# A change to a kernel

A Trainium2 kernel in raw Bass. Each change is traced through the code before it is run; then its result is given, and at the end why.

## The inputs

From the reference program:

~~~python
D_MODEL = 1024
BATCH = 1
SEQ = 256
DEPTH = 1
N_HEADS_DIL = 6
N_HEADS_MOBA = 6
N_HEADS_MEM = 4
N_HEADS_MIX = N_HEADS_DIL + N_HEADS_MOBA + N_HEADS_MEM
HEAD_DIM = D_MODEL // N_HEADS_MIX
W_DIL = N_HEADS_DIL * HEAD_DIM
W_MOBA = N_HEADS_MOBA * HEAD_DIM
W_MEM = N_HEADS_MEM * HEAD_DIM
MIX_WIDTH = W_DIL + W_MOBA + W_MEM
IN_WIDTH = 3 * W_DIL + 3 * W_MOBA + W_MEM
DIL_CONFIGS = ((128, 1), (512, 4), (2048, 16))
BAND_BLOCK = 128
MOBA_BLOCK = 256
MOBA_TOPK = 3
MOBA_QBLOCK = 128
MEM_LEN = 256
PEER_HEADS = 8
PEER_NKEYS = 128
PEER_EXPERTS = PEER_NKEYS * PEER_NKEYS
PEER_TOPK = 16
PEER_DKEY = 256
PEER_CHUNK = 128
RMS_EPS = 1e-6
NEG_INF = -1e30
DEPTH_2 = 2
CHUNK = 64
Q_BLOCK = 128
EPS = 1e-6
HEAD_DIM_2 = 64
FOX_HEADS = 8
FOX_W = FOX_HEADS * HEAD_DIM_2
SB_HEADS = 8
SB_W = SB_HEADS * HEAD_DIM_2
MLA_HEADS = 8
MLA_Q_RANK = 384
MLA_KV_RANK = 256
MLA_NOPE = 64
MLA_ROPE = 32
MLA_V = 64
MLA_W = MLA_HEADS * MLA_V
ROPE_BASE = 10000.0
N_BRANCH = 3
def setup_inputs(seed=0):
    out = dict(first_inputs(seed))
    for name, value in second_inputs(seed + 1).items():
        if name != "x":
            out[name + "_2"] = value
    return out
def setup_inputs(seed=0):
    import zlib
    import numpy as np
    out = dict(_drawn_inputs(seed))
    spreads = {}
    factors = {'qg_dil': 4.753,
     'kg_dil': 4.646,
     'qg_moba': 3.911,
     'kg_moba': 4.167,
     'qg_mem': 4.331,
     'kg_mem': 3.908,
     'g_memtok': 3.229,
     'og_dil': 3.725,
     'og_moba': 3.534,
     'og_mem': 4.26,
     'g_ffn': 2.944,
     'g_mix_2': 2.832,
     'b_ada_2': 5.403,
     'g_mla_q_2': 8.0,
     'w_mla_uq_2': 2.874,
     'g_mla_kv_2': 8.0}
    for name, (base, spread) in spreads.items():
        noise = np.random.default_rng([zlib.crc32(name.encode()), seed]).standard_normal(out[name].shape)
        drawn = base * np.exp(spread * noise) if base else spread * noise
        out[name] = jnp.asarray(drawn.astype(out[name].dtype))
    for name, factor in factors.items():
        out[name] = (out[name] * factor).astype(out[name].dtype)
    return out
~~~

## The kernel

This version passes the check below. Parts that the changes do not touch are left out, as marked.

~~~python
import math
from contextlib import ExitStack
import numpy as np
import concourse.bass as bass
from concourse import mybir
F32 = mybir.dt.float32
F32R = mybir.dt.float32r
U32 = mybir.dt.uint32
I32 = mybir.dt.int32
ALU = mybir.AluOpType
ACT = mybir.ActivationFunctionType
AX_X = mybir.AxisListType.X
P = 128
D = 1024
DC = D // P
S = 256
# ... lines 17 to 25 left out
RING = 6
W_IN_QK, W_IN_V, MEM_K, MEM_V, W_OUT1, PEER_Q = 14, 8, 2, 2, 8, 16
# ... lines 28 to 33 left out
S_QK = 0
# ... lines 35 to 39 left out
S_PQ = S_OUT1 + W_OUT1
S_PEER = S_PQ + PEER_Q
S_LAYER = S_PEER + PEER_SLOTS
PQ_PLAIN = 2
PQ_HALVES = 2 * (PEER_Q - PQ_PLAIN)
PEER_HALVES = PQ_HALVES + 2 * PEER_SLOTS
L_QL, L_KVL, L_F, L_KR, L_FQK, L_FV, L_SQK, L_SV, L_UQ, L_UK, L_UV, L_GATE, L_WO, L_OUT, L_FFN, L_SLOTS = (
# ... lines 47 to 58 left out
T_QK, T_MEM, T_V, T_MEM_V, T_VM, T_PQ, T_KEYS, T_LAYER = (
# ... lines 60 to 70 left out
LT_QL, LT_KVL, LT_FKR, LT_FQK, LT_FV, LT_SQK, LT_SV, LT_UQ, LT_UK, LT_UV, LT_GATE, L_TILES = (
    int(x) for x in np.cumsum([0, 3, 2, 1, 8, 2, 8, 2, 8, 4, 2, 24]))
assert L_TILES % 2 == 0
W_MIX, W_FFN, L_WIDE = 0, 1, 2
# ... lines 75 to 146 left out
V_GMIX, V_GMEM, V_GQK, V_OG, V_GFFN, V_C, V_GFIN, V_B2, V_LAYER = (
# ... lines 148 to 150 left out
VN = V_LAYER + NLAYER * VL_COLS
def build(nc, stream, consts, early, vecs, x_in, mem_in, keys_in, pos_in, cond_in, sel_in, ada_in, out):
    with ExitStack() as ctx:
        def sb(name, shape, dt=F32):
            return ctx.enter_context(nc.sbuf_tensor(name, shape, dt))
        def sem(name):
            return ctx.enter_context(nc.semaphore(name))
        ring = sb("ring", [P, RING, 1024])
        xT_at = nc.sbuf_base
        xT = sb("xT", [P, DC, S])
        uT_at = nc.sbuf_base
        uT = sb("uT", [P, DC, S])
        cst = sb("cst", [P, C_KEEP])
        vec = sb("vec", [P, VN])
# ... lines 165 to 167 left out
        cond = sb("cond", [P, D])
# ... lines 169 to 181 left out
        roots = sb("roots", [P, 2, 512])
        root, rstd = roots[:, 0, :], roots[:, 1, :]
        act2 = sb("act2", [P, 2, S])
        wgt2 = sb("wgt2", [P, 2, S])
        sums_sb = nc.alloc_sbuf_tensor_at("token_sums", [P, 4, 512], F32, offset=sums_at)
        assert nc.sbuf_base - sums_at == 4 * 4 * 512
# ... lines 188 to 190 left out
        class Cut:
            def __init__(self):
                self.at = 0
            def __call__(self, *shape):
# ... lines 195 to 197 left out
                assert self.at <= NKEY * S
# ... lines 199 to 209 left out
        memT = cut(DC, S)
        bias = cut(12, 384)
        qk = cut(16, S)
        pairsq = cut(8, 512)
        v_dil = cut(2, 384)
        v_moba = cut(2, 384)
# ... lines 216 to 221 stand in the diff
        qry = cut(16, S)
        keysT = cut(16, 128)
# ... lines 224 to 228 left out
        assert cut.at <= query_end
# ... lines 230 to 241 left out
        assert cut.at <= NKEY * S
# ... lines 243 to 247 left out
        x_kept = nc.dram_tensor("x_kept", (P, DC, S), F32, kind="Internal").ap()
        cond_kept = nc.dram_tensor("cond_kept", (P, D), F32, kind="Internal").ap()
        acts_kept = nc.dram_tensor("acts_kept", (P, AHEAD - KEPT, S), F32, kind="Internal").ap()
        BACK = 8
        assert (AHEAD - KEPT) % BACK == 0 and AHEAD - KEPT <= KEPT
# ... lines 253 to 295 left out
        assert 2 * DC * FW <= 24 * S
# ... lines 297 to 301 left out
        token_root = sb("token_root", [P, 2])
# ... lines 303 to 305 left out
        bank = [ctx.enter_context(nc.psum_tensor(f"bank{i}", [P, 512], F32)) for i in range(8)]
# ... lines 307 to 310 left out
        loaded = [sem(f"slot{i}_loaded") for i in range(RING)]
        slot_begun = sem("slot_begun")
        x_loaded = [sem(f"x{i}_loaded") for i in range(4)]
# ... lines 314 to 322 left out
        bias_ready = sem("bias_ready")
        x_sq = sem("input_squared_chunk_ready")
# ... lines 325 to 330 stand in the diff
        mem_normed = sem("mem_normed")
        og_sq = sem("head_pair_squared")
        og_sum = sem("group_square_sums_ready")
        og_root = sem("group_root_ready")
        og_chunk = sem("group_normed_chunk_ready")
        p_sq = sem("mixed_squared_chunk_ready")
# ... lines 337 to 342 stand in the diff
        pnorm_ready = sem("pair_normed")
        tile_full = sem("tile_full")
        tile_out = sem("tile_evicted")
# ... lines 346 to 355 left out
        mix_taken = sem("mix_taken")
# ... lines 357 to 371 left out
        phi_chunk = sem("mixed_normed_high_chunk_ready")
        plo_chunk = sem("mixed_normed_low_chunk_ready")
# ... lines 374 to 382 stand in the diff
        acts_back = [sem(f"acts{g}_back") for g in range((AHEAD - KEPT) // BACK)]
        ada_early_loaded = [sem(f"ada_early{i}_loaded") for i in range(8)]
# ... lines 385 to 391 stand in the diff
        y_step = sem("expert_sum_step")
        y_bank = sem("last_expert_sum_bank_done")
# ... lines 394 to 409 left out
        row_ready = sem("inverse_rows_ready")
# ... lines 411 to 460 left out
        def _(sp):
            for k in range(4):
                sp.dma_start(xT[:, 2 * k:2 * k + 2, :], x_in[:, 2 * k:2 * k + 2, :]).then_inc(x_loaded[k], 16)
            for s in range(2):
                sp.dma_start(ring[:, s, :], stream[s]).then_inc(loaded[s], 16)
            sp.dma_start(memT, mem_in).then_inc(mem_loaded, 16)
            for s in range(2, RING):
                sp.dma_start(ring[:, s, :], stream[s]).then_inc(loaded[s], 16)
            sp.dma_start(erl, early).then_inc(early_loaded, 16)
            sp.dma_start(cst[:, 512:C_KEEP], consts[:, 512:C_KEEP]).then_inc(cst_loaded, 16)
            sp.dma_start(cond[:, :], cond_in).then_inc(cond_loaded, 16)
            sp.dma_start(pos_i[:, :], pos_in).then_inc(pos_loaded, 16)
            nfirst = (S_PEER // RING) - 1
            for n in range(RING, 5 * RING):
                sp.wait_ge(slot_begun, n + 2 - RING)
                row = FIRST_ROWS[n] if n < S_OUT1 else n
                sp.dma_start(ring[:, n % RING, :], stream[row]).then_inc(loaded[n % RING], 16)
            with sp.Fori(5, 1 + nfirst) as it:
                for s in range(RING):
                    sp.wait_ge(slot_begun, it * RING + (s + 2 - RING))
# ... lines 481 to 489 stand in the diff
            def row_of(n):
                if n < S_PEER or n > S_PEER + 2 * AHEAD:
# ... lines 492 to 497 left out
            def put_act(i):
                sp.wait_ge(gelu_done, i + 2)
                sp.dma_start(acts_kept[:, i - KEPT, :], act2[:, i % 2, :]).then_inc(act_put[i % 2], 16)
            def acts_return(g):
                rows = slice(g * BACK, (g + 1) * BACK)
                for side in range(2):
                    sp.wait_ge(act_put[side], (AHEAD - KEPT) // 2 * 16)
                sp.wait_ge(w_ready, (g + 1) * BACK)
                sp.dma_start(G[:, rows, :], acts_kept[:, rows, :]).then_inc(acts_back[g], 16)
# ... lines 507 to 509 left out
            with sp.Fori(first + 1, put) as it:
                for s in range(RING):
                    refill(it, s, it * (2 * RING) + (2 * s - S_PEER - 1))
            for n in range(put * RING, last * RING):
# ... lines 514 to 517 left out
                if k == AHEAD + 8:
                    sp.wait_ge(pg_full, S // 4)
                    sp.dma_start(cond[:, :], cond_kept).then_inc(cond_back, 16)
                    sp.dma_start(xT[:, :, :], x_kept).then_inc(x_back, 16)
# ... lines 522 to 525 left out
            with sp.Fori(last + 1, S_LAYER // RING) as it:
                for s in range(RING):
                    refill(it, s, it * RING + s)
            with sp.Fori(0, NLAYER) as l:
                for n in range(L_SLOTS):
                    sp.wait_ge(slot_begun, l * L_SLOTS + (S_LAYER + n + 2 - RING))
                    sp.dma_start(ring[:, n % RING, :], stream[l * L_SLOTS + (S_LAYER + LAYER_ROWS[n])])\
                        .then_inc(loaded[n % RING], 16)
            for pair in range(4):
                sp.wait_ge(fin_ready, pair * 2 + 2)
                sp.dma_start(out[:, pair * 2:pair * 2 + 2, :], uT[:, pair * 2:pair * 2 + 2, :]).then_inc(stored, 16)
            sp.wait_ge(stored, 64)
        @block.tensor
        def _(pe):
            def slot(n, uses=0):
                pe.wait_ge(loaded[n % RING], (uses + (n // RING + 1)) * 16)
                return ring[:, n % RING, :]
            def free_bank(t):
# ... lines 544 to 550 stand in the diff
                    if fresh is not None:
                        pe.wait_ge(fresh[0], fresh[1] + (c + 1))
# ... lines 553 to 559 stand in the diff
                for c in range(kc):
                    if c % per == 0:
                        w = slot(n + c // per, uses)
                    for tt in range(2):
                        m = pe.matmul(bank[b0 + tt][:, 0:width], src[:, c, tt * P:(tt + 1) * P],
                                      w[:, (c % per) * width:(c % per + 1) * width],
                                      start=c == 0, stop=c == kc - 1)
                        if c % per == 0 and tt == 0:
                            m.then_inc(slot_begun, 1)
                m.then_inc(tile_full, 2)
            def sum_squares(o, c, first, last):
                return pe.matmul(o, ONES, sq[:, c, :], start=first, stop=last)
            def idle_products(n):
                for _ in range(n):
                    pe.matmul(bank[3][:, 0:P], IDENT, ONES, start=True, stop=True)
            def token_sums(o, c, first, last):
                for tt in range(2):
                    m = pe.matmul(o[:, tt:tt + 1], sq[:, c, tt * P:(tt + 1) * P], ONES[:, 0:1],
                                  start=first and tt == 0, stop=last, skip_group_check=True)
                return m
            def inverse_rows(o, n):
                pe.wait_ge(inv_ready, n)
                for tt in range(2):
                    m = pe.matmul(o[:, tt * P:(tt + 1) * P], token_inv[:, tt:tt + 1].to_broadcast([P, P]), IDENT,
                                  start=tt == 0, stop=True, skip_group_check=True)
                m.then_inc(row_ready, 1)
            def pair_sum(p):
                pe.wait_ge(psq_ready, p + 1)
# ... lines 588 to 604 stand in the diff
                    pe.wait_ge(mem_sq, 1)
                    for c in range(DC):
                        m = sum_squares(bank[2][:, 0:S], c, c == 0, c == DC - 1)
# ... lines 608 to 610 left out
            def scores(a):
# ... lines 612 to 615 left out
                for q, keys, col in (((0, S, 0), (1, S, 256)) if full else ((0, P, 0), (1, S, P))):
                    m = pe.matmul(b[:, col:col + keys], qk[p0:p0 + HD, qt, q * P:(q + 1) * P],
                                  qk[p0:p0 + HD, kt, 0:keys], start=True, stop=True)
# ... lines 619 to 643 left out
            begun = {kind: 0 for kind in pieces}
            def project_values(kind):
                n, t, src, per, width = pieces[kind]
# ... lines 647 to 649 left out
                if k == 0:
                    pe.wait_ge(tile_out, t)
                for c in range(k * per, (k + 1) * per):
                    for tt in range(2):
# ... lines 654 to 656 left out
                        if c % per == 0 and tt == 0:
                            m.then_inc(slot_begun, 1)
                if c == DC - 1:
                    m.then_inc(tile_full, 2)
# ... lines 661 to 666 left out
            for a in range(16 + 3):
# ... lines 668 to 681 left out
                if 0 <= a - 3:
                    if a - 3 in (0, 6, 10):
                        pe.wait_ge(tile_out, {0: T_V, 6: T_MEM_V, 10: T_VM}[a - 3] + 2)
                    values(a - 3)
            def mix_part(j, chunks, first, last):
                w = slot(S_OUT1 + j)
                for i, c in enumerate(chunks):
                    if j == 0:
                        pe.wait_ge(og_chunk, PAIR_CHUNK.index(c) + 1)
                    m = pe.matmul(bank[j][:, 0:S], w[:, c * P:(c + 1) * P], oT[:, c, :],
                                  start=first and i == 0, stop=last and i == len(chunks) - 1)
                    if i == 0 and last:
                        m.then_inc(slot_begun, 1)
                if last:
# ... lines 696 to 702 stand in the diff
            pe.wait_ge(score_read, 16)
            for j in range(4):
# ... lines 705 to 708 left out
                mix_part(j, PAIR_CHUNK[3:5], False, False)
            for j in range(4):
# ... lines 711 to 723 stand in the diff
                    cc = (h % 2) * 4 + c
                    hi = part_hi[:, h % 4, c * P:c * P + width]
                    lo = part_lo[:, h % 4, c * P:c * P + width]
                    o, first, last = outs(cc)
                    if fresh is not None:
                        pe.wait_ge(fresh[0], fresh[1] + (cc + 1))
                    m = pe.matmul(o, hi, u(cc), start=first, stop=False)
                    if c == 0 and h % 2 == 0:
                        m.then_inc(slot_begun, 1)
                    if c == 0 and h % 2 and unread:
                        m.then_inc(slot_begun, unread)
                    m = pe.matmul(o, hi, l(cc), start=False, stop=False)
                    if c == 0:
# ... lines 737 to 746 stand in the diff
                               lambda c: u_hi[:, c, :], lambda c: u_lo[:, c, :],
                               (plo_chunk, 0) if j == PQ_PLAIN else None)
                m.then_inc(tile_full, 1)
            pe.wait_ge(keys_loaded, 16)
            pe.wait_ge(tile_out, T_KEYS)
            for j in range(8):
                tt, g0 = j // 4, (j % 4) * 4
                b = free_bank(T_KEYS + j)
                for g in range(4):
                    side, h = (g0 + g) // 8, (g0 + g) % 8
                    m = pe.matmul(b[:, g * P:(g + 1) * P], qry[:, 2 * h + side, tt * P:(tt + 1) * P],
                                  keysT[:, g0 + g, :], start=True, stop=True)
                m.then_inc(tile_full, 1)
# ... lines 760 to 767 left out
            def sum_half(h, before, wi, first, tokens=(0, 1)):
# ... lines 769 to 771 left out
                for tt in tokens:
# ... lines 773 to 777 left out
                    if tt == 0 and h % 2 == 0:
                        m.then_inc(slot_begun, 1)
# ... lines 780 to 809 left out
            for i in range(6):
                if i < 2:
                    pe.wait_ge(tile_out, T_LAYER - 1 + i)
# ... lines 813 to 860 left out
            for l in range(NLAYER):
                uses, tiles = l * (L_SLOTS // RING), l * L_TILES
# ... lines 863 to 868 left out
                def layer_bank(t):
                    pe.wait_ge(tile_out, tiles + (T_LAYER + evicted_before(t)))
                    return bank[(T_LAYER + t) % 2]
                def project(n, t, fresh=None, width=P, unread=0, ended=1):
# ... lines 873 to 876 left out
                    m.then_inc(tile_full, 1)
                def project_two(n, t, fresh):
                    layer_bank(t)
                    layer_bank(t + 1)
                    for half in range(2):
                        pe.wait_ge(lo_ready, before + (2 * n + 3 + half))
                        for c in range(4):
                            cc = 4 * half + c
                            pe.wait_ge(fresh[0], fresh[1] + (cc + 1))
                            for side in range(2):
# ... lines 887 to 890 left out
                                if c == 0 and side == 0:
                                    m.then_inc(slot_begun, 1)
# ... lines 893 to 898 left out
                                if cc == DC - 1:
                                    m.then_inc(tile_full, 1)
                def project_tokens(n, b0):
                    for c in range(DC):
# ... lines 903 to 905 left out
                        for tt in range(2):
                            o, rows = bank[b0 + tt][:, :], slice(tt * P, (tt + 1) * P)
                            m = pe.matmul(o, u_hi[:, c, rows], hi, start=c == 0, stop=False)
                            if tt == 0 and h % 2 == 0:
                                m.then_inc(slot_begun, 1)
# ... lines 911 to 914 left out
                    m.then_inc(tile_full, 2)
# ... lines 916 to 944 left out
                for j in range(8):
                    w = slot(S_LAYER + L_UQ + j // 2, uses)
                    b = layer_bank(LT_UQ + j)
                    for c in range(3):
                        m = pe.matmul(b[:, 0:S], w[:, ((j % 2) * 3 + c) * P:((j % 2) * 3 + c + 1) * P], qlT[:, c, :],
                                      start=c == 0, stop=c == 2)
                        if c == 0 and j % 2 == 0:
                            m.then_inc(slot_begun, 1)
                    m.then_inc(tile_full, 1)
                for j in range(4):
                    w = slot(S_LAYER + L_UK + j // 2, uses)
                    b = layer_bank(LT_UK + j)
                    for c in range(2):
                        m = pe.matmul(b[:, 0:S], w[:, ((j % 2) * 2 + c) * P:((j % 2) * 2 + c + 1) * P], kvlT[:, c, :],
                                      start=c == 0, stop=c == 1)
                        if c == 0 and j % 2 == 0:
                            m.then_inc(slot_begun, 1)
                    m.then_inc(tile_full, 1)
# ... lines 963 to 966 left out
                def gate_logits(j):
# ... lines 968 to 971 left out
                    m.then_inc(tile_full, 1)
# ... lines 973 to 1035 left out
                def branch_out_ahead(jj):
                    pe.wait_ge(tile_out, tiles + (T_LAYER + LT_GATE + NUNIT - 1 + jj))
# ... lines 1038 to 1055 left out
                for jj in range(4, 24):
                    if jj >= 6:
                        pe.wait_ge(mix_taken, mixed + (M_OUT1 + jj - 3))
# ... lines 1059 to 1065 left out
                def out_chunks(j, chunks, begun=0):
                    for c in chunks:
# ... lines 1068 to 1073 left out
                        if c == 0:
                            m.then_inc(slot_begun, 1)
                        m = pe.matmul(o, hi, m_lo[:, c, :], start=False, stop=False)
                        if c == chunks[0] and begun:
                            m.then_inc(half_begun, begun)
                        m = pe.matmul(o, lo, m_hi[:, c, :], start=False, stop=c == DC - 1)
                    return m
                pe.wait_ge(mix_taken, mixed + (M_OUT1 + 22))
# ... lines 1082 to 1087 left out
                for j in range(2, 8):
                    pe.wait_ge(mix_taken, mixed + (M_OUT1 + 24 + j - 3))
# ... lines 1090 to 1098 left out
                def ffn_up(f, k, more, before, fresh=None):
                    if f >= 2:
                        pe.wait_ge(silu_done, more + (f - 1))
                    ffn_in(k, 2 * (f % 2), before, fresh).then_inc(g_full, 1)
# ... lines 1103 to 1114 left out
                pe.wait_ge(mix_taken, l * L_MIX + M_OUT1 + L_MIX)
# ... lines 1116 to 1127 left out
            inverse_rows(bank[2][:, S:2 * S], NLAYER + 2)
        @block.scalar
        def _(act):
            def evict(t, dst, more=0, func=ACT.Copy, scale=1.0, bias=0.0, width=S, rows=P, at=None):
                act.wait_ge(tile_full, more + (t + 1))
                src = bank[t % 2 if at is None else at][0:rows, 0:width]
                return act.activation(dst, src, func, scale=scale, bias=bias).then_inc(tile_out, 1)
            def square(dst, src, scale=D ** -0.5):
                return act.activation(dst, src, ACT.Square, scale=scale)
            def root_of(dst, src, scale=1.0):
                return act.activation(dst, src, ACT.Sqrt, scale=scale, bias=small[:, 0:1])
            act.dma_start(cst[:, 0:512], consts[:, 0:512]).then_inc(ones_loaded, 16)
            act.dma_start(vec[:, :], vecs).then_inc(vec_loaded, 16)
            act.preload_act_table(ACT.Sqrt)
            for c in range(DC):
                if c % 2 == 0:
                    act.wait_ge(x_loaded[c // 2], 16)
                square(sq[:, c, :], xT[:, c, :]).then_inc(x_sq, 1)
            act.wait_ge(bias_ready, 1)
            act.wait_ge(x_sum, 1)
            root_of(root[:, 0:S], bank[2][:, 0:S]).then_inc(x_root, 1)
            act.wait_ge(mem_loaded, 16)
            for c in range(DC):
                m = square(sq[:, c, :], memT[:, c, :])
# ... lines 1152 to 1156 left out
            def pair_root(p):
                act.wait_ge(psum_ready, p + 1)
                if p >= 1:
# ... lines 1160 to 1167 stand in the diff
                    act.wait_ge(cond_loaded, 16)
                    act.activation(cond[:, :], cond[:, :], ACT.Silu).then_inc(cond_ready, 1)
# ... lines 1170 to 1186 left out
            def copy(a):
# ... lines 1188 to 1191 left out
                act.activation(pt_sb[:, a % 2, 0:w], bank[4][:, 0:w], ACT.Copy).then_inc(pt_copied, 1)
            def square_pair(p):
                act.wait_ge(out_taken, p + 1)
                square(sq[:, p, :], oT[:, PAIR_CHUNK[p], :], 1.0).then_inc(og_sq, 1)
            for a in range(16 + 2):
                if a in (3, 7, 13):
                    t, v, width = {3: (T_V, v_dil, 384), 7: (T_MEM_V, v_mem, 256), 13: (T_VM, v_moba, 384)}[a]
                    for tt in range(2):
                        evict(t + tt, v[:, tt, :], width=width)
# ... lines 1201 to 1210 left out
                if a == 16:
                    act.wait_ge(og_sum, 2)
                    root_of(root[:, 0:S], bank[5][:, 0:S], 1.0 / 384).then_inc(og_root, 1)
                    root_of(root[:, S:2 * S], bank[5][:, S:2 * S], 1.0 / 256).then_inc(og_root, 1)
            square_pair(6)
            square_pair(7)
            act.wait_ge(og_sum, 3)
            root_of(wgt2[:, 0, :], bank[4][:, 0:S], 1.0 / 384).then_inc(og_root, 1)
# ... lines 1219 to 1224 stand in the diff
                    act.wait_ge(half_begun, before + (h - 2))
                act.activation(part_hi[:, h % 4, 0:width], ring[:, n % RING, (h % 2) * width:(h % 2 + 1) * width],
                               ACT.Copy).then_inc(hi_ready, 1)
            def split_slot(n, k, uses, before):
                for h in (2 * k, 2 * k + 1):
                    split_half(n, h, uses, before)
            def high_parts(k, turns, slots=12):
                split_slot(S_PEER + k, k, turns * (slots // RING), turns * (2 * slots) + PQ_HALVES)
            def query_high(h):
# ... lines 1234 to 1240 stand in the diff
                act.activation(u_hi[:, c, :], memT[:, c, :], ACT.Copy).then_inc(phi_chunk, 1)
            query_high(2)
# ... lines 1243 to 1249 stand in the diff
                    query_high(3)
                if j == 6:
# ... lines 1252 to 1266 left out
            for j in range(8):
                evict(T_KEYS + j, simi[:, j // 4, (j % 4) * 4:(j % 4) * 4 + 4, :].rearrange("p a b -> p (a b)"),
                      width=512)
# ... lines 1270 to 1278 left out
            def last_columns(n):
                last = hot_j[n % 4][:, 2:4, :].rearrange("p a b -> p (a b)")
                act.activation(last, last, ACT.Relu, scale=-1.0, bias=1.0).then_inc(col_last, 1)
# ... lines 1282 to 1285 left out
            for i in range(KEPT // 6 * 6 - 6, KEPT):
# ... lines 1287 to 1291 left out
                if i == TURN_AT:
                    act.wait_ge(turn_full, 1)
                    act.activation(pickT[:, 0:2, :].rearrange("p a b -> p (a b)"), bank[2][:, :], ACT.Copy)
# ... lines 1295 to 1302 stand in the diff
                    act.drain()
                    last_columns(0)
# ... lines 1305 to 1311 left out
            def keep_grid(n):
                act.wait_ge(pg_scaled, n + 1)
                act.activation(G[:, KEPT:NKEY, n * 4:n * 4 + 4],
                               bank[GRID_BANK[n % 4]][:, :].rearrange("p (t i) -> p i t", t=4)[:, KEPT:NKEY, :],
                               ACT.Copy).then_inc(pg_out, 1)
# ... lines 1317 to 1367 left out
            def square_chunk(c, at):
                act.wait_ge(x_chunk, at + (c + 1))
                act.activation(sq[:, c, :], xT[:, c, :], ACT.Square, scale=D ** -0.5).then_inc(sq_chunk, 1)
            def square_root(dst, src, scale):
                return act.activation(dst, src, ACT.Sqrt, scale=scale, bias=small[:, 0:1])
            def take_wide_root(w, tokens=True):
                act.wait_ge(wide_sum, w)
                if tokens:
                    square_root(token_root[:, :], bank[2][:, 0:2], 1.0).then_inc(wide_root, 1)
                else:
                    square_root(root[:, 0:S], bank[2][:, 0:S], 1.0).then_inc(wide_root, 1)
            def high_chunk(c, at, shift):
                act.wait_ge(u_chunk, at + (c + 1))
                act.activation(u_hi[:, c, :], uT[:, c, :], ACT.Identity, bias=shift).then_inc(uhi_chunk, 1)
            def keep_sums(row, done, at):
                act.wait_ge(done, at)
                act.activation(sums_sb[:, row, :], bank[4 + row][:, :], ACT.Copy).then_inc(sums_kept, 1)
            for l in range(NLAYER):
# ... lines 1386 to 1388 left out
                uses, wide = l * (L_SLOTS // RING), l * (L_WIDE * DC)
                def forget_and_rotary_high(h):
                    for n in range(L_F, L_FQK):
                        act.wait_ge(loaded[(S_LAYER + n) % RING], (uses + ((S_LAYER + n) // RING + 1)) * 16)
                    act.wait_ge(half_begun, l * L_HALVES + (PEER_HALVES + h - 2))
                    act.activation(forget_columns(part_hi, h), forget_weights(h), ACT.Copy)
                    act.activation(rotary_columns(part_hi, h), rotary_weights(h), ACT.Copy).then_inc(hi_ready, 1)
# ... lines 1396 to 1416 left out
                def ev_heads(t, dst, scale=1.0):
                    act.wait_ge(tile_full, tiles + (T_LAYER + t + 1))
                    for i in range(2):
                        m = act.activation(dst[i], bank[t % 2][i * HD:(i + 1) * HD, 0:S], ACT.Copy, scale=scale)
                    m.then_inc(tile_out, 1)
                def evict_slot(k):
# ... lines 1423 to 1426 left out
                    elif k == U_FKR:
                        act.wait_ge(tile_full, tiles + (T_LAYER + LT_FKR + 1))
# ... lines 1429 to 1431 left out
                        act.activation(kr_raw[HD:HD + 32, 0, :], b[64:96, 0:S], ACT.Copy).then_inc(tile_out, 1)
# ... lines 1433 to 1490 left out
                def unit_copy(u):
# ... lines 1492 to 1496 left out
                    act.activation(pt_sb[:, a % 2, 0:384], bank[4 + u % 2][:, 0:384], ACT.Copy).then_inc(pt_copied, 1)
# ... lines 1498 to 1535 left out
                def merged_high(c):
                    act.wait_ge(merged_ready, l * DC + (c + 1))
                    act.activation(m_hi[:, c, :], merged[:, c, :], ACT.Copy).then_inc(mhi_chunk, 1)
# ... lines 1539 to 1606 left out
        def _(pool):
            def low_half(n, h, before):
                pool.wait_ge(hi_ready, before + (h + 1))
                pool.tensor_tensor(part_lo[:, h % 4, :], ring[:, n % RING, (h % 2) * 512:(h % 2 + 1) * 512],
# ... lines 1611 to 1618 left out
            def column_hots(n):
                if n >= 4:
                    pool.wait_ge(pg_full, n - 3)
                for t in (0, 1):
                    m = pool.tensor_scalar(hot_j[n % 4][:, t, :], cst[:, C_IOTA:C_IOTA + P],
# ... lines 1624 to 1631 stand in the diff
                pool.dma_start(ada_late[:, slab, :], ada_in[NLAYER * ADA - ADA_LAST + n])\
                    .then_inc(last_loaded[slab], 16)
            def late_modulations():
                used = NLAYER * ADA - ADA_EARLY - ADA_LAST + 1
                pool.wait_ge(mix_full, M_OUT1 + L_MIX)
                pool.dma_start(cond[:, :], cond_kept).then_inc(cond_again, 16)
# ... lines 1638 to 1659 left out
        def _(v):
            def normed(dst, src, gain, r, done):
                return v.scalar_tensor_tensor(dst, src, gain, r, ALU.mult, ALU.mult).then_inc(done, 1)
            def inverse_of_tokens(n):
                v.reciprocal(token_inv[:, :], token_root[:, :]).then_inc(inv_ready, 1)
                v.wait_ge(row_ready, n)
            inv_rows = bank[2][:, S:2 * S]
# ... lines 1667 to 1682 stand in the diff
                if p < 8:
                    v.wait_ge(tile_out, T_QK + 2 * p + 2)
                    pair = qk[:, 2 * p:2 * p + 2, :].rearrange("p a b -> p (a b)")
                    v.tensor_tensor(pairsq[:, p, :], pair, pair, ALU.mult).then_inc(psq_ready, 1)
                if p == 0:
# ... lines 1688 to 1690 left out
                    for c in range(DC):
                        m = v.scalar_tensor_tensor(memT[:, c, :], memT[:, c, :], vec[:, V_GMEM + c:V_GMEM + c + 1],
# ... lines 1693 to 1699 left out
                if p >= 1:
                    v.wait_ge(proot_ready, p)
                    v.reciprocal(rstd[:, :], root[:, :]).then_inc(pnorm_ready, 1)
                    v.drain()
                    for j in range(2):
                        t = 2 * (p - 1) + j
                        v.scalar_tensor_tensor(qk[:, t, :], qk[:, t, :], vec[:, V_GQK + t:V_GQK + t + 1],
                                               rstd[:, j * S:(j + 1) * S], ALU.mult, ALU.mult)
# ... lines 1708 to 1753 left out
            def take(p):
                v.wait_ge(pv_full, 2 * p + 2)
                v.tensor_copy(oT[:, PAIR_CHUNK[p], :], bank[6 + p % 2][:, 0:S]).then_inc(out_taken, 1)
            def take_group(g):
                r, src, pairs = ((rstd[:, 0:S], root[:, 0:S], (0, 1, 2)),
# ... lines 1759 to 1807 left out
            for j in range(M_OUT1):
                v.wait_ge(mix_full, j + 1)
                v.tensor_tensor(xT[:, j, :], bank[j][:, 0:S], xT[:, j, :], ALU.add).then_inc(mix_taken, 1)
# ... lines 1811 to 1815 left out
                    modulation_early(2 * j - 2)
                    modulation_early(2 * j - 1)
# ... lines 1818 to 1829 stand in the diff
                    modulation_early(12 + h // 4)
                if h >= 24 and h % 2:
                    modulation_early(4 + h // 2)
            v.drain()
            def top16(groups, width, src, rest, val, idx):
                for g in groups:
                    v.max(val(g)[:, 0:8], src(g))
                v.drain()
                for g in groups:
                    v.max_index(idx(g)[:, 0:8], val(g)[:, 0:8], src(g))
                    v.match_replace(rest(g), val(g)[:, 0:8], src(g), LOWEST)
# ... lines 1841 to 1850 left out
            for tt in range(2):
                v.wait_ge(tile_out, T_KEYS + 4 * (tt + 1))
# ... lines 1853 to 1855 left out
                v.wait_ge(tile_out, T_KEYS + 8)
# ... lines 1857 to 1906 left out
                rest_of_half(S_PEER + h // 2, h, PQ_HALVES)
            v.wait_ge(lo_ready, PQ_HALVES + 2 * POOL_LOWS)
# ... lines 1909 to 1916 stand in the diff
                    low_ahead(2 * KEPT + n - 1)
                    low_ahead(2 * KEPT + n)
# ... lines 1919 to 1930 left out
            def split_weights(src, i):
                v.tensor_copy(w_hi[:, i % 2, :], src)
                v.drain()
                v.tensor_tensor(w_lo[:, i % 2, :], src, w_hi[:, i % 2, :], ALU.subtract).then_inc(w_ready, 1)
# ... lines 1935 to 1944 left out
            def modulation(r, it):
                v.wait_ge(ada_loaded[r], it * 16 + 16)
                w = ada_late[:, r, :]
                v.tensor_tensor_reduce(w, w, cond[:, :], 1.0, 0.0, ALU.mult, ALU.add,
# ... lines 1949 to 2023 left out
            for l in range(NLAYER):
# ... lines 2025 to 2058 left out
                for k in range(1, U_END):
# ... lines 2060 to 2062 left out
                    if k == U_FKR + 1:
                        v.wait_ge(tile_out, l * L_TILES + T_LAYER + LT_KVL + 2)
# ... lines 2065 to 2082 left out
                    if k == U_SIDE + 3:
                        v.wait_ge(rope_ready, 1)
                        v.wait_ge(tile_out, l * L_TILES + T_LAYER + LT_FKR + 1)
# ... lines 2086 to 2107 left out
                v.wait_ge(tile_out, l * L_TILES + T_LAYER + LT_UQ + 8)
# ... lines 2109 to 2443 left out
~~~

## The check

Each version is built for the chip and then run in the instruction-level simulator with its race detector on. The run must end, and the outputs must be finite and agree with the reference within bounds. A version can fail by a data race, a semaphore race, a deadlock, NaN or inf, wrong values, a read of memory that it has not written, or a refusal by the build. The simulator fills memory that was never written with NaN and refuses most reads of bytes that still belong to an earlier tile. The race detector takes semaphore waits and drains, with what follows from them, as order. Queue order serves between TensorE's matmuls and transposes, except in the row-tile case below; on another engine it does not order a compute instruction's write after an earlier compute instruction's read, whatever the distance. It also counts as data races, when nothing orders them, two engines on one PSUM bank and 32-partition quadrant, reads included; two matmuls from different row tiles of one tiling mode into one bank and quadrant; and two Pool instructions in which different Q7 cores both read or both write the same 16 partitions, the cores being counted from each operand's start partition. A wait on an engine's compute instruction covers its earlier compute instructions. Most reads of SBUF or PSUM bytes last written under another tensor's name are refused, padding included.

## Change 1, to the kernel above

~~~diff
--- before.py
+++ after.py
@@ -216,6 +216,7 @@
         v_mem = cut(2, 256)
         oT = cut(8, S)
         ada_early = cut(8, D)
+        x_scaled, p_scaled = oT, qk[:, 0:DC, :]
         cut = Cut()
         cut.at = KEPT * S
         qry_at = cut.at
@@ -325,6 +326,7 @@
         x_sum = sem("input_square_sum_ready")
         x_root = sem("input_root_ready")
         x_normed = sem("input_normed_chunk_ready")
+        x_times_gain = sem("input_times_gain_chunk_ready")
         mem_sq = sem("mem_squares_ready")
         mem_sum = sem("mem_square_sum_ready")
         mem_root = sem("mem_root_ready")
@@ -337,6 +339,7 @@
         p_sum = sem("mixed_square_sum_ready")
         p_root = sem("mixed_root_ready")
         p_normed = sem("mixed_normed_chunk_ready")
+        p_times_gain = sem("mixed_times_gain_chunk_ready")
         psq_ready = sem("pair_squares_ready")
         psum_ready = sem("pair_sums_ready")
         proot_ready = sem("pair_roots_ready")
@@ -374,9 +377,8 @@
         first_loaded = [sem(f"ada_first{i}_loaded") for i in range(4)]
         last_loaded = [sem(f"ada_last{i}_loaded") for i in range(2)]
         ada_used = sem("ada_used")
-        x_put = sem("residual_in_dram")
+        inputs_put = sem("residual_and_condition_in_dram")
         x_back = sem("residual_back")
-        cond_put = sem("condition_in_dram")
         cond_back = sem("condition_back")
         cond_again = sem("condition_back_for_last_modulations")
         act_put = [sem(f"act{i}_in_dram") for i in range(2)]
@@ -385,7 +387,6 @@
         ada_early_used = sem("ada_early_used")
         rows_set = sem("forget_rows_of_ones_set")
         cum_moved = sem("forget_sums_moved")
-        mod_ready = sem("mod_ready")
         a_full = sem("expert_act_full")
         gelu_done = sem("gelu_done")
         w_ready = sem("expert_weight_ready")
@@ -481,9 +482,9 @@
                     sp.dma_start(ring[:, s, :], stream[it * RING + s]).then_inc(loaded[s], 16)
             sp.wait_ge(mix_taken, M_OUT1)
             sp.dma_start(keysT, keys_in).then_inc(keys_loaded, 16)
-            sp.dma_start(x_kept, xT[:, :, :]).then_inc(x_put, 16)
+            sp.dma_start(x_kept, xT[:, :, :]).then_inc(inputs_put, 16)
             sp.wait_ge(cond_ready, 1)
-            sp.dma_start(cond_kept, cond[:, :]).then_inc(cond_put, 16)
+            sp.dma_start(cond_kept, cond[:, :]).then_inc(inputs_put, 16)
             def refill(it, s, row):
                 sp.wait_ge(slot_begun, it * RING + (s + 2 - RING))
                 sp.dma_start(ring[:, s, :], stream[row]).then_inc(loaded[s], 16)
@@ -544,7 +545,7 @@
                 if t >= 2:
                     pe.wait_ge(tile_out, t - 1)
                 return bank[t % 2]
-            def linear(n, t, src, kc, uses=0, width=P, fresh=None):
+            def linear(n, t, src, kc, uses=0, width=P, fresh=None, begun=1):
                 w = slot(n, uses)
                 b = free_bank(t)
                 for c in range(kc):
@@ -553,7 +554,7 @@
                     m = pe.matmul(b[0:width, 0:S], w[:, c * width:(c + 1) * width], src[:, c, :],
                                   start=c == 0, stop=c == kc - 1)
                     if c == 0:
-                        m.then_inc(slot_begun, 1)
+                        m.then_inc(slot_begun, begun)
                 m.then_inc(tile_full, 1)
                 return m
             def tokens_major(n, b0, src, kc, per, width, uses=0):
@@ -588,17 +589,33 @@
                 if p >= 2:
                     pe.wait_ge(proot_ready, p - 1)
                 pe.matmul(bank[6 + p % 2][:, :], BONES, pairsq[:, p, :], start=True, stop=True).then_inc(psum_ready, 1)
+            def scaled_chunk(n, c, j, src, ready):
+                pe.wait_ge(ready, c + 1)
+                m = pe.matmul(bank[j][:, 0:S], ring[:, (n + j) % RING, c * P:(c + 1) * P], src[:, c, :],
+                              start=c == 0, stop=c == DC - 1)
+                return m
             pe.wait_ge(ones_loaded, 16)
             for c in range(DC):
                 pe.wait_ge(x_sq, c + 1)
                 m = sum_squares(bank[2][:, 0:S], c, c == 0, c == DC - 1)
             m.then_inc(x_sum, 1)
-            idle_products(14)
-            for j in range(W_IN_QK + MEM_K):
+            slot(S_QK)
+            slot(S_QK + 1)
+            for c in range(DC):
+                m = scaled_chunk(S_QK, c, 0, x_scaled, x_times_gain)
+                if c == 0:
+                    m.then_inc(slot_begun, 1)
+                if c == DC - 1:
+                    m.then_inc(tile_full, 1)
+                m = scaled_chunk(S_QK, c, 1, x_scaled, x_times_gain)
+            m.then_inc(tile_full, 1)
+            for j in range(1, W_IN_QK + MEM_K):
                 if j == W_IN_QK:
                     pe.wait_ge(mem_normed, 1)
-                if j < W_IN_QK:
-                    linear(S_QK + j, T_QK + j, uT, DC, fresh=(x_normed, 0) if j == 0 else None)
+                if j == 1:
+                    pass
+                elif j < W_IN_QK:
+                    linear(S_QK + j, T_QK + j, uT, DC, fresh=(x_normed, 0) if j == 2 else None, begun=2 if j == 2 else 1)
                 else:
                     linear(S_QK + j, T_QK + j, memT, DC)
                 if j == 1:
@@ -696,7 +713,7 @@
                     m.then_inc(mix_full, 1)
             def mixed_sum(c):
                 pe.wait_ge(p_sq, c + 1)
-                m = token_sums(bank[0], c, c == 0, c == DC - 1)
+                m = token_sums(bank[3][:, S:2 * S], c, c == 0, c == DC - 1)
                 if c == DC - 1:
                     m.then_inc(p_sum, 1)
             pe.wait_ge(tile_out, T_PQ)
@@ -711,13 +728,23 @@
                 mix_part(j, PAIR_CHUNK[5:8], False, True)
             for j in range(4, 8):
                 mix_part(j, PAIR_CHUNK, True, True)
+                if j == 5:
+                    pe.wait_ge(mix_taken, 4)
                 for c in {4: (), 5: (0, 1), 6: (2, 3), 7: (4, 5)}[j]:
                     mixed_sum(c)
-            mixed_sum(6)
-            mixed_sum(7)
-            idle_products(3)
-            inverse_rows(bank[2][:, S:2 * S], 1)
-            idle_products(4)
+            slot(S_PQ)
+            slot(S_PQ + 1)
+            for j in range(PQ_PLAIN):
+                for c in range(DC):
+                    m = scaled_chunk(S_PQ, c, j, p_scaled, p_times_gain)
+                    if c == 0:
+                        m.then_inc(slot_begun, 1)
+                    if (j, c) == (0, 1):
+                        mixed_sum(6)
+                        mixed_sum(7)
+                    if (j, c) == (0, 4):
+                        inverse_rows(bank[2][:, S:2 * S], 1)
+                m.then_inc(tile_full, 1)
             def passes(h, before, outs, u, l, fresh=None, width=P, unread=0, ended=1):
                 pe.wait_ge(lo_ready, before + (h + 1))
                 for c in range(4):
@@ -737,10 +764,8 @@
                         m.then_inc(half_begun, ended if h % 2 == 0 else 1)
                     m = pe.matmul(o, lo, u(cc), start=False, stop=last)
                 return m
-            for j in range(PEER_Q):
-                if j < PQ_PLAIN:
-                    linear(S_PQ + j, T_PQ + j, memT, DC, fresh=(p_normed, 0) if j == 0 else None)
-                    continue
+            assert T_PQ % 2 == 0
+            for j in range(PQ_PLAIN, PEER_Q):
                 b = free_bank(T_PQ + j)
                 for h in (2 * (j - PQ_PLAIN), 2 * (j - PQ_PLAIN) + 1):
                     m = passes(h, 0, lambda c: (b[:, 0:S], c == 0, c == DC - 1),
@@ -1160,8 +1185,11 @@
                     act.wait_ge(pnorm_ready, p)
                 act.activation(root[:, :], bank[6 + p % 2][:, :], ACT.Sqrt, scale=1.0 / HD,
                                bias=small[:, 0:1]).then_inc(proot_ready, 1)
-            for j in range(W_IN_QK + MEM_K):
-                evict(T_QK + j, qk[:, j, :])
+            for j in range(1, W_IN_QK + MEM_K):
+                if j == 2:
+                    act.wait_ge(tile_out, T_QK + 2)
+                if j >= 2:
+                    evict(T_QK + j, qk[:, j, :])
                 if j == 1:
                     act.wait_ge(mem_sum, 1)
                     root_of(wgt2[:, 0, :], bank[2][:, 0:S]).then_inc(mem_root, 1)
@@ -1219,6 +1247,8 @@
             for c in range(DC):
                 act.wait_ge(mix_taken, c + 1)
                 square(sq[:, c, :], xT[:, c, :]).then_inc(p_sq, 1)
+                act.activation(p_scaled[:, c, :], xT[:, c, :], ACT.Copy, scale=vec[:, V_GFFN + c:V_GFFN + c + 1])\
+                    .then_inc(p_times_gain, 1)
             def split_half(n, h, uses, before, width=512):
                 act.wait_ge(loaded[n % RING], (uses + (n // RING + 1)) * 16)
                 if not isinstance(before, int) or before + h >= 4:
@@ -1234,7 +1264,7 @@
                 split_half(S_PQ + PQ_PLAIN + h // 2, h, 0, 0)
             query_high(0)
             act.wait_ge(p_sum, 1)
-            root_of(token_root[:, :], bank[0][:, 0:2]).then_inc(p_root, 1)
+            root_of(token_root[:, :], bank[3][:, S:S + 2]).then_inc(p_root, 1)
             query_high(1)
             for c in range(DC):
                 act.wait_ge(p_normed, c + 1)
@@ -1243,7 +1273,10 @@
             for j in range(PEER_Q):
                 if 2 <= j < PEER_Q - 2:
                     query_high(2 * j)
-                evict(T_PQ + j, qry[:, j, :])
+                if j == PQ_PLAIN:
+                    act.wait_ge(tile_out, T_PQ + PQ_PLAIN)
+                if j >= PQ_PLAIN:
+                    evict(T_PQ + j, qry[:, j, :])
                 if 2 <= j < PEER_Q - 2:
                     query_high(2 * j + 1)
                 if j == 1:
@@ -1295,8 +1328,7 @@
                     act.activation(pickT[:, 3, :], bank[2][:, S:2 * S], ACT.Copy, scale=-1.0)
                     act.activation(pickT[:, 2, :], bank[3][:, 0:S], ACT.Copy).then_inc(turn_out, 1)
                 if i == KEPT - 1:
-                    act.wait_ge(x_put, 16)
-                    act.wait_ge(cond_put, 16)
+                    act.wait_ge(inputs_put, 32)
                     act.drain()
                     column_distance(0)
                     column_distance(1)
@@ -1624,8 +1656,7 @@
                                            pickT[:, 1, n * 4 + t:n * 4 + t + 1], None, ALU.is_equal)
                 m.then_inc(col_ready, 1)
             pool.wait_ge(turn_out, 1)
-            pool.wait_ge(x_put, 16)
-            pool.wait_ge(cond_put, 16)
+            pool.wait_ge(inputs_put, 32)
             for n in range(S // 4):
                 column_hots(n)
             def fetch_last(slab, n):
@@ -1667,16 +1698,22 @@
             v.memset(small[:, :], EPS)
             v.drain().then_inc(bias_ready, 1)
             v.wait_ge(vec_loaded, 16)
+            for c in range(DC):
+                if c % 2 == 0:
+                    v.wait_ge(x_loaded[c // 2], 16)
+                v.tensor_scalar(x_scaled[:, c, :], xT[:, c, :], vec[:, V_GMIX + c:V_GMIX + c + 1], None, ALU.mult)\
+                    .then_inc(x_times_gain, 1)
             for lo, n in ((0, 3), (6, 3), (12, 2)):
                 g = vec[:, V_GQK + lo:V_GQK + lo + n]
                 v.tensor_scalar(g, g, SCALE, None, ALU.mult)
-            for k in range(4):
-                v.wait_ge(x_loaded[k], 16)
             v.wait_ge(x_root, 1)
             v.reciprocal(rstd[:, 0:S], root[:, 0:S])
             v.drain()
             for c in range(DC):
                 normed(uT[:, c, :], xT[:, c, :], vec[:, V_GMIX + c:V_GMIX + c + 1], rstd[:, 0:S], x_normed)
+            for j in range(2):
+                v.wait_ge(tile_full, T_QK + j + 1)
+                v.tensor_tensor(qk[:, j, :], bank[j][:, 0:S], rstd[:, 0:S], ALU.mult).then_inc(tile_out, 1)
             v.wait_ge(early_loaded, 16)
             v.wait_ge(cst_loaded, 16)
             for p in range(9):
@@ -1818,12 +1855,18 @@
             rest_of_half(S_PQ + PQ_PLAIN, 0, 0)
             v.wait_ge(p_root, 1)
             inverse_of_tokens(1)
+            v.tensor_copy(rstd[:, 0:S], inv_rows)
+            def scale_query(j):
+                v.wait_ge(tile_full, T_PQ + j + 1)
+                v.tensor_tensor(qry[:, j, :], bank[j][:, 0:S], rstd[:, 0:S], ALU.mult).then_inc(tile_out, 1)
             for c in range(DC):
                 normed(memT[:, c, :], xT[:, c, :], vec[:, V_GFFN + c:V_GFFN + c + 1], inv_rows, p_normed)
+            scale_query(0)
             rest_of_half(S_PQ + PQ_PLAIN, 1, 0)
             for c in range(DC):
                 v.wait_ge(phi_chunk, c + 1)
                 v.tensor_tensor(u_lo[:, c, :], memT[:, c, :], u_hi[:, c, :], ALU.subtract).then_inc(plo_chunk, 1)
+            scale_query(1)
             for h in range(2, PQ_HALVES):
                 rest_of_half(S_PQ + PQ_PLAIN + h // 2, h, 0)
                 if h % 4 == 3 and h < 16:
@@ -1909,8 +1952,7 @@
             for h in range(2 * POOL_LOWS, 2 * KEPT):
                 low_ahead(h)
             v.wait_ge(turn_out, 1)
-            v.wait_ge(x_put, 16)
-            v.wait_ge(cond_put, 16)
+            v.wait_ge(inputs_put, 32)
             for n in range(4):
                 row_hots(n)
                 if n % 2:
~~~

### Trace

1. The diff, in order.
   - `x_scaled` names `oT`; `p_scaled` names `qk[:, 0:DC, :]`. Two chunk semaphores are added.
   - `x_put` and `cond_put` become `inputs_put`; `mod_ready` goes.
   - `linear` gains `begun`. `scaled_chunk` is added, and tiles T_QK+0 and +1 run on it, interleaved over banks 0 and 1.
   - Mixed sums move from bank 0 to `bank[3][:, S:2 * S]`, with a wait on `mix_taken` 4. `idle_products` calls go.
   - Query tiles 0 and 1 use `p_scaled`, with the last sums and `inverse_rows` issued between their products.
   - ScalarE stops evicting those four tiles and writes `p_scaled`. VectorE writes `x_scaled`, evicts the four tiles times `rstd`, and copies `inv_rows` into `rstd`.

2. Do the input formulas still agree? The old tile was W.T @ (x·gain·r). Each token has one r, a column of the output, so W.T @ (x·gain) multiplied by `rstd[:, 0:S]` is equal up to rounding. The ones product puts the sum on every partition, so row p of `rstd` holds the right values. Values agree.

3. Who writes `x_scaled` before PE reads it? VectorE waits `vec_loaded`, then `x_loaded[0..3]` at c = 0, 2, 4, 6, and increments `x_times_gain` per chunk. PE waits c + 1: 1 first, 5 at c=4, 8 last. The later `take` writes to `oT` follow `pv_full`, a PE instruction after these products. The removed four-wait loop is replaced by the waits inside the chunk loop. The hidden location of `erl` does not let more be said about aliases.

4. Are ring slots released too early? Slot 0 sets `slot_begun` to 1; tile 1 adds none; tile 2 adds 2 at its c=0, giving 3. Refill n=6 waits 2 and n=7 waits 3, so both start after tile 2 began and all products on ring slots 0 and 1 were complete. n=8 waits 4, tile 3's begin. The total matches again. All six slots were preloaded, so PE needs no refill first.

5. Tile counts at the start. `tile_full` becomes 1 at (c=7, j=0), then 2. VectorE waits 1 and 2, reads bank 0 and bank 1, and makes `tile_out` 1 and 2. PE tile 2 waits `tile_out` 1, tile 3 waits 2. ScalarE waits `tile_out` 2 before its first eviction, so its increments cannot substitute for VectorE's. PE's j=1 branch still runs the memory sums in bank 2: `mem_sq` comes from ScalarE after its bank 2 root read. No cycle: before its two evictions VectorE waits for `vec_loaded`, `x_loaded` and `x_root`, and for no tile.

6. `rstd` at the start: reciprocal, `v.drain()`, then both evictions. At p=0 the pair product waits `tile_out` 2, which covers its `qk` operands. At p=1 the wait for `tile_out` 4 precedes the new reciprocal into `rstd`, and so closes the write after the eviction reads.

7. Does `p_scaled` overwrite live `qk`? Chunk c is written after `mix_taken` c+1. VectorE raised that after `mix_full`, raised by PE after the score products. VectorE's own uses of `qk` are earlier than its `mix_taken`. The bytes stay in the same named storage as the other cuts. `vec` gain columns have long been loaded, and a per-partition scale is a legal ScalarE operand.

8. Bank 3 sums. `mixed_sum(0)` runs at j=5, after `mix_taken` 4, so VectorE has finished reading bank 3. By the Trainium skill's PSUM page, the starting product clears bits for the whole bank but keeps data. The mix result there is already taken; column 1 then finds a clear bit and overwrites, and later chunks accumulate on both. ScalarE reads columns S and S+1 after `p_sum`, and the printed PE lines write nothing else to bank 3 nearby.

9. Slots in the mixed stage. S_OUT1 = 14+8+2+2 = 26, S_PQ = 34; 34 % 6 = 4 and 35 % 6 = 5. Slot 35's refill waits `slot_begun` 31, reached during the mix parts. Increments at c=0 of each j keep one per slot. For bank 0, `p_times_gain` 1 follows `mix_taken` 1; bank 1 starts after the count reached 8.

10. Could the inserted sums deadlock? At (0,1) PE waits `p_sq` 8; all eight mix tiles were already issued, so VectorE and ScalarE can supply it. ScalarE runs `query_high(0)` on slot 36, whose refill needs `slot_begun` 32. It then makes `p_root`; VectorE makes `inv_ready` 1, and PE at (0,4) issues `inverse_rows` into bank 2, freed by `mix_taken` 4. `row_ready` releases VectorE. None waits on query tile 0.

11. Query tiles. VectorE takes tile 0 at `tile_full` T_PQ+1, then supplies the low parts, then tile 1. PE's tile 2 waits `tile_out` T_PQ+1 and does not need tile 1's eviction. `query_high(4)` waits for half passes of tile 2, whose low parts VectorE issued earlier. ScalarE waits T_PQ+2 before evicting tile 2. Counts close.

12. Is `tensor_copy(rstd[:, 0:S], inv_rows)` visible to `scale_query(0)`? The `tile_full` wait does not depend on the copy, and no drain is printed. Eight full-width `normed` instructions stand between. The Trainium skill's VectorE page measures staleness between consecutive operations and says one intervening operation removes it. This is a read after a write, whereas the stated distance-independent refusal concerns a write after a read. It stays the weakest ordering. `scale_query(1)` is closed outright: `phi_chunk` follows ScalarE's wait on `p_normed`, which covers the copy.

13. Is the copy itself a write after an unordered read? Earlier `rstd` reads raised `og_chunk`, PE waited on that before `mix_full`, and VectorE waited on `mix_full`. Closed.

14. `inputs_put`: two DMAs in flight add 16 each. Every printed waiter asks for 32, the full total, so partial completions cannot pass it. ScalarE, Pool and VectorE each wait before reusing the saved bytes.

15. Does `qry` meet `p_scaled`? `qry` starts at KEPT*S and KEPT is left out, so no overlap is shown. Weighing all: counts, banks and values close. The riskiest new access is `scale_query(0)` reading `rstd`, separated from its write by the eight `normed(memT...)` instructions; a strict detector would call it a data race. The forecast leans to a pass, with that as the main alternative.

Verdict before the run: it passes the check (chance of passing: 57 in 100).

### Result

The version failed with a data race.

~~~text
RaceCondition: Single-core race (core 0)
READ(roots) without proper synchronization with prior op WRITE(roots) which is DVE instruction #284, but this READ is only synchronized with DVE instructions through #283.
Prior Instruction I-15890 : DVE TensorCopy wait:S[inverse_rows_ready]>=1 out=[dt.float32@roots_set+512:[[1024, 128], [1, 256]]] in=[dt.float32@bank2_set+256:[[512, 128], [1, 256]]] 
Current Instruction I-15900 : DVE TensorTensor wait:S[tile_full]>=23 out=[dt.float32@arena_set+10240:[[32768, 128], [1, 256]]] in=[dt.float32@bank0_set:[[512, 128], [1, 256]], dt.float32@roots_set+512:[[1024, 128], [1, 256]]] op=AluOpType.mult  update:S[tile_evicted]++1
~~~

## Trying a fix

Steps 12 and 15 named this access. The prior write, DVE #284 (I-15890), is `v.tensor_copy(rstd[:, 0:S], inv_rows)`; the reader I-15900, waiting `tile_full` 23, is `scale_query(0)`, ordered only through #283. A drain before it supplies the order; `phi_chunk` already gives it to `scale_query(1)`.

~~~diff
--- before.py
+++ after.py
@@ -1862,4 +1862,5 @@
             for c in range(DC):
                 normed(memT[:, c, :], xT[:, c, :], vec[:, V_GFFN + c:V_GFFN + c + 1], inv_rows, p_normed)
+            v.drain()
             scale_query(0)
             rest_of_half(S_PQ + PQ_PLAIN, 1, 0)
~~~

The drain completes the copy and the eight `normed` instructions before `scale_query(0)` reads `rstd`. It changes no semaphore count, tile or buffer, and all it waits for is earlier VectorE work, so it cannot form a cycle. The remaining risk is a second fault behind the first: the arena places of `p_scaled` and `qry`, or a later reuse of `rstd`, rest partly on left-out lines. A pass is likely. Chance of passing: 88 in 100.

The patched version passed the check.

The pass confirms that order between the copy and `scale_query(0)` was all that was missing; the patched version was not run on a chip. The drain cures the fault and keeps the whole change. It orders more than the fault needs, since it waits for the eight `normed` instructions as well as the copy. `v.wait_ge(p_normed, 1)` before `scale_query(0)` would, by the printed lines, cover just the copy and the first of them.

## Why change 1 failed

The check's rule decides: waits and drains make order, and queue position on VectorE does not. Before the change ScalarE evicted the query tiles without `rstd`, and `normed` read `inv_rows` behind the wait on `row_ready`.

On a chip the stale read is unlikely here: the VectorE page reports stale data between two consecutive operations, and that one intervening operation removes it. Eight stand between. It also says the engine's pipeline flush is no visibility fence, and neither version was run on a chip, so harm is not settled.

The trace in hindsight. Step 12 found the exact pair and the missing drain, and then weighed it wrongly. It used the page's remark about one intervening operation, a chip measurement, to answer a question about the detector, which counts waits and drains. It also took "whatever the distance", said of a write after a read, as a reason to treat a read after a write more mildly; the check grants queue order to TensorE alone.

The code showed the answer: the first-stage evictions have `v.drain()` between the reciprocal into `rstd` and the reads, and the copy has neither a drain nor a `then_inc`. Tracing the wait on `tile_full` back through `inverse_rows` to `inv_ready` would have ended at the reciprocal, one instruction short of the copy.

Step 15 named this as the main alternative but ranked it below a pass. Step 12's claim for `scale_query(1)` holds, and step 6 credits the printed drain correctly; the patched version passed with both places unchanged.

To carry over. When a VectorE instruction reads what an earlier VectorE instruction wrote, follow each wait between them back to the last VectorE increment it covers; if for every such wait that increment precedes the write, and no drain stands between, this check reports a race however many instructions intervene.
